# A change to a kernel

A Trainium2 kernel in Tile. Each change is traced through the code before it is run; then its result is given, and at the end why.

## The inputs

From the reference program:

~~~python
D_MODEL = 1024
BATCH = 1
SEQ = 512
DEPTH = 1
CHUNK = 64
N_META = 16
HEAD_DIM = 64
D_RW = D_MODEL // 2
H_RW = D_RW // HEAD_DIM
D_FX = D_MODEL // 2
H_FX = D_FX // HEAD_DIM
LORA_W = 64
LORA_A = 64
LORA_G = 128
D_FF = 4 * D_MODEL
QBLK = 128
C_RW = 3 * D_RW + LORA_W + LORA_A + LORA_G
C_FX = 3 * D_FX + H_FX
C_GATE = 2 * D_MODEL
C_IN = C_RW + C_FX + C_GATE
NORM_EPS = 1e-6
GN_EPS = 64e-5
DECAY_OFFSET = 0.5
kernel_name = "rwkv7_fox_gated_hybrid_trunk"
_drawn_inputs = setup_inputs
def setup_inputs(seed: int = 0) -> dict:
    key = jax.random.key(seed)
    ks = jax.random.split(key, 26)
    nrm = lambda k, shape, s: jax.random.normal(k, shape, jnp.float32) * s
    L = DEPTH
    return {
        "x": nrm(ks[0], (BATCH, SEQ, D_MODEL), 1.0),
        "meta": nrm(ks[1], (N_META, D_MODEL), 1.0),
        "norm_mix": 1.0 + nrm(ks[2], (L, D_MODEL), 0.02),
        "w_in": nrm(ks[3], (L, D_MODEL, C_IN), D_MODEL ** -0.5),
        "b_gate": nrm(ks[4], (L, C_GATE), 0.1),
        "b_f": 1.0 + nrm(ks[5], (L, H_FX), 0.5),
        "tm_mu": jax.random.uniform(ks[6], (L, C_RW), jnp.float32),
        "w0": jax.random.uniform(ks[7], (L, D_RW), jnp.float32, -4.0, 1.0),
        "w_lora_up": nrm(ks[8], (L, LORA_W, D_RW), LORA_W ** -0.5),
        "a0": nrm(ks[9], (L, D_RW), 0.1),
        "a_lora_up": nrm(ks[10], (L, LORA_A, D_RW), LORA_A ** -0.5),
        "g_lora_up": nrm(ks[11], (L, LORA_G, D_RW), LORA_G ** -0.5),
        "k_k": 0.85 + nrm(ks[12], (L, D_RW), 0.05),
        "k_a": 1.0 + nrm(ks[13], (L, D_RW), 0.05),
        "r_k": nrm(ks[14], (L, H_RW, HEAD_DIM), 0.1),
        "lnx_g": 1.0 + nrm(ks[15], (L, D_RW), 0.02),
        "lnx_b": nrm(ks[16], (L, D_RW), 0.02),
        "q_gain": 1.0 + nrm(ks[17], (L, HEAD_DIM), 0.02),
        "k_gain": 1.0 + nrm(ks[18], (L, HEAD_DIM), 0.02),
        "w_out_rw": nrm(ks[19], (L, D_RW, D_MODEL), D_RW ** -0.5),
        "w_out_fx": nrm(ks[20], (L, D_FX, D_MODEL), D_FX ** -0.5),
        "w_o": nrm(ks[21], (L, D_MODEL, D_MODEL), D_MODEL ** -0.5),
        "norm_mlp": 1.0 + nrm(ks[22], (L, D_MODEL), 0.02),
        "w_up": nrm(ks[23], (L, D_MODEL, D_FF), D_MODEL ** -0.5),
        "w_down": nrm(ks[24], (L, D_FF, D_MODEL), D_FF ** -0.5),
    }
def setup_inputs(seed=0):
    import zlib
    import numpy as np
    out = dict(_drawn_inputs(seed))
    spreads = {}
    factors = {'norm_mix': 3.954,
     'b_gate': 3.612,
     'a0': 4.921,
     'k_k': 64.0,
     'k_a': 3.592,
     'lnx_g': 186.686,
     'lnx_b': 196.254,
     'q_gain': 38.164,
     'k_gain': 38.022,
     'norm_mlp': 12.945}
    for name, (base, spread) in spreads.items():
        noise = np.random.default_rng([zlib.crc32(name.encode()), seed]).standard_normal(out[name].shape)
        drawn = base * np.exp(spread * noise) if base else spread * noise
        out[name] = __import__('jax').numpy.asarray(drawn.astype(out[name].dtype))
    for name, factor in factors.items():
        out[name] = (out[name] * factor).astype(out[name].dtype)
    return out
~~~

## The kernel

This version passes the check below.

~~~python
import math
from contextlib import ExitStack
import concourse.bass as bass
import concourse.tile as tile
from concourse import mybir
from concourse._compat import with_exitstack
F32 = mybir.dt.float32
F32R = mybir.dt.float32r
BF16 = mybir.dt.bfloat16
I32 = mybir.dt.int32
AF = mybir.ActivationFunctionType
ALU = mybir.AluOpType
AX = mybir.AxisListType
PSUM = bass.MemoryType.PSUM
DRAM = bass.MemoryType.DRAM
T = 528
NM = 16
S = 512
TP = 576
PADT = TP - T
NCH = 9
NBG = 7
HOLD = [None]*16
GB = 2
HT = T // 2
KB = 8
CDEC = math.exp(-0.5)
C_MU = 0
C_W0 = 14
C_A0 = 18
C_KK = 22
C_KA = 26
C_RK = 30
C_LG = 34
C_LB = 38
C_QG = 42
C_KG = 43
C_BG = 44
C_BF = 60
C_GN = 61
N_PAR = 69
B_LORA = 0
B_GD = 1
B_FL = 2
B_PAIR = 3
B_GATE = 3 + 24
def bc(ap, dim, n):
    shape = list(ap.shape)
    shape.insert(dim, n)
    return ap.unsqueeze(dim).to_broadcast(shape)
@with_exitstack
def kernel_body(ctx, tc, ht, x, win, par, cst, gain, lora, wout, wo, wup, wdn, out, dbg=None):
    nc = tc.nc
    dbg = dbg or {}
    mm = nc.tensor.matmul
    act = nc.scalar.activation
    V, G, A = nc.vector, nc.gpsimd, nc.scalar
    def dump(name, ap):
        if name in dbg:
            nc.sync.dma_start(dbg[name], ap)
    cp = ctx.enter_context(tc.tile_pool(name="cp", bufs=1))
    wp = ctx.enter_context(tc.tile_pool(name="wp", bufs=2))
    dr = ctx.enter_context(tc.tile_pool(name="dr", bufs=1, space=DRAM))
    xs = []
    cs = cp.tile([128, 4, 128], F32, name="cs")
    pr = cp.tile([128, N_PAR], F32, name="pr")
    ident, ones_blk, tmask, cmask = (cs[:, i, :] for i in range(4))
    pr1 = cp.tile([128, 14], F32, name="pr1")
    prh = cp.tile([128, 4, 4], F32, name="prh")
    qg8 = cp.tile([128, 1], F32, name="qg8")
    eps = cp.tile([128, 1], F32, name="eps")
    smask = cp.tile([128, NCH, 64], BF16, name="smask")
    def rsqrt(x, pool, tag, shape, iters=3):
        y = pool.tile(shape, F32, name=tag + "y", tag=tag + "y")
        w = pool.tile(shape, F32, name=tag + "w", tag=tag + "w")
        V.tensor_scalar(y.bitcast(I32), x.bitcast(I32), -0.5, float(0x5F3759DF), ALU.mult, ALU.add)
        c = 1.0
        for _ in range(iters):
            V.tensor_tensor(w, x, y, ALU.mult)
            V.tensor_tensor(w, w, y, ALU.mult)
            V.scalar_tensor_tensor(y, w, 3.0 * c * c, y, ALU.subtract, ALU.mult)
            c = -2.0 * c ** 3
        V.tensor_scalar(y, y, 1.0 / c, None, ALU.mult)
        return y
    def load_h(src, low, tag, bufs, behind=None):
        raw = wp.tile([128, 512], F32, name=tag + "raw", bufs=bufs[0])
        nc.sync.dma_start(raw, src)
        hi = wp.tile([128, 512], F32R, name=tag + "hi", bufs=bufs[1])
        lo = wp.tile([128, 512], F32R, name=tag + "lo", bufs=bufs[2])
        c = A.copy(hi, raw)
        if behind is not None:
            after(c, behind)
        low.tensor_tensor(lo, raw, hi.bitcast(F32), ALU.subtract)
        return hi, lo
    def load_w(src, low=V):
        return [load_h(src[:, 512 * j:512 * j + 512], low, "w", (3, 3, 3)) for j in range(2)]
    def wk(w, k):
        return [x[:, 128 * (k % 4):128 * (k % 4) + 128] for x in w[k // 4]]
    def after(ins, prev):
        tc.add_manual_dep(ins.ins, prev.ins.name, mybir.DependencyInfo(mybir.DependencyClass.NoSync, mybir.DependencyReason.DATA),
                          reason="one accumulation at a time")
    def pinned(prev):
        p = nc.scalar.preload_act_table_set("natural_log_exp_and_others")
        after(p, prev)
        return p
    def split(hi, lo, x):
        A.copy(hi, x)
        V.tensor_tensor(lo, x, hi.bitcast(F32), ALU.subtract)
    def passes(w, x):
        return ((w[0], x[0]), (w[0], x[1]), (w[1], x[0]))
    yp = ctx.enter_context(tc.tile_pool(name="yp", bufs=1))
    y_rw = yp.tile([128, 4, S], F32, name="y_rw")
    y_fx = yp.tile([128, 4, S], F32, name="y_fx")
    gates_d = [dr.tile([128, S], F32, name=f"gd{i}") for i in range(16)]
    with ExitStack() as st:
        up = st.enter_context(tc.tile_pool(name="up", bufs=1))
        ps = st.enter_context(tc.tile_pool(name="ps", bufs=2, space=PSUM))
        def ppj(name="ppj"):
            return ps.tile([128, 512], F32, name=name, tag="pj", bufs=2)
        def pat(name="pat"):
            return ps.tile([128, 512], F32, name=name, tag="at", bufs=2)
        def psm(name="psm"):
            return ps.tile([128, 512], F32, name=name, tag="sm", bufs=3)
        def pbg(name="pbg"):
            return ps.tile([128, 512], F32, name=name, tag="bg", bufs=1)
        uhi = up.tile([128, KB, T], F32R, name="uhi")
        ulo = up.tile([128, KB, T], F32R, name="ulo")
        U = (uhi, ulo)
        V.memset(eps, 1e-6)
        nc.scalar.preload_act_table_set("natural_log_exp_and_others")
        with tc.tile_pool(name="xp", bufs=2) as xp:
            ones = xp.tile([128, 128], F32, name="ones", bufs=1)
            V.memset(ones, 1.0)
            xt = xp.tile([128, 2, KB, HT], F32, name="xt", bufs=1)
            for t in range(2):
                for c in range(4):
                    nc.sync.dma_start(xt[:, t, 2 * c:2 * c + 2, :].rearrange("p a b -> p (a b)"), ht[t, c])
                if t == 0:
                    nc.sync.dma_start(pr, par)
                    w_first = load_w(win[B_FL], G)
            nc.sync.dma_start(cs.rearrange("p a b -> p (a b)"), cst)
            rss = []
            for t in range(2):
                pq = psm("pss")[:, :HT]
                for c in range(4):
                    sq = xp.tile([128, 2, HT], F32, name="sq", bufs=3)
                    act(sq, xt[:, t, 2 * c:2 * c + 2, :], AF.Square)
                    if c == 0:
                        acc = xp.tile([128, HT], F32, name="acc")
                        V.tensor_tensor(acc, sq[:, 0, :], sq[:, 1, :], ALU.add)
                    else:
                        for k in range(2):
                            V.tensor_tensor(acc, acc, sq[:, k, :], ALU.add)
                mm(pq, ones, acc, start=True, stop=True)
                rs = xp.tile([128, HT], F32, name="rs")
                act(rs, pq, AF.Ln, bias=eps, scale=1.0 / 1024)
                act(rs, rs, AF.Exp, scale=-0.5)
                rss.append(rs)
            for t in range(2):
                tk = slice(HT * t, HT * t + HT)
                for c in range(4):
                    for k in range(2 * c, 2 * c + 2):
                        V.scalar_tensor_tensor(xt[:, t, k, :], xt[:, t, k, :], pr[:, C_GN + k:C_GN + k + 1], rss[t], ALU.mult, ALU.mult)
                    kk = slice(2 * c, 2 * c + 2)
                    A.copy(uhi[:, kk, tk], xt[:, t, kk, :])
                    (V, G)[c % 2].tensor_tensor(ulo[:, kk, tk], xt[:, t, kk, :], uhi[:, kk, tk].bitcast(F32), ALU.subtract)
        V.tensor_scalar(pr1, pr[:, C_MU:C_MU + 14], -1.0, 1.0, ALU.mult, ALU.add)
        V.tensor_scalar(prh[:, 0, :], pr[:, C_W0:C_W0 + 4], 0.5, None, ALU.mult)
        V.tensor_scalar(prh[:, 1, :], pr[:, C_A0:C_A0 + 4], 0.5, None, ALU.mult)
        V.tensor_scalar(prh[:, 2, :], pr[:, C_KA:C_KA + 4], 0.5, None, ALU.mult)
        V.tensor_scalar(prh[:, 3, :], pr[:, C_KA:C_KA + 4], -0.5, 1.0, ALU.mult, ALU.add)
        V.tensor_scalar(qg8, pr[:, C_QG:C_QG + 1], 0.125, None, ALU.mult)
        G.memset(smask, 1.0)
        G.memset(smask[:, :, 0:1], 0.0)
        def proj(blk, evac, parts=((0, HT), (HT, T)), w=None):
            w = w or load_w(win[blk], G)
            for a0, a1 in parts:
                po = ppj("pj")[:, :a1 - a0]
                n = 0
                for k in range(KB):
                    for a, b in passes(wk(w, k), U):
                        mm(po, a, b[:, k, a0:a1], start=n == 0, stop=n == 23)
                        n += 1
                evac(po, slice(a0, a1))
        SEQ = ((NM, T),)
        rp = st.enter_context(tc.tile_pool(name="rp", bufs=1))
        def tshift(blk, dst):
            tm = rp.tile([128, 1 + T], F32, name="tm")
            V.memset(tm[:, 0:1], 0.0)
            def evac(po, sl):
                act(tm[:, sl.start + 1:sl.stop + 1], po, AF.Copy, scale=pr[:, C_MU + blk:C_MU + blk + 1])
                V.scalar_tensor_tensor(dst[:, sl], po, pr1[:, blk:blk + 1], tm[:, sl], ALU.mult, ALU.add)
            return evac
        fF = rp.tile([8, T], F32, name="fF", tag="lc")
        fF_d = dr.tile([8, T], F32, name="fF_d")
        f0 = rp.tile([8, T], F32, name="f0", tag="tha")
        f1 = rp.tile([8, T], F32, name="f1", tag="sq")
        proj(B_FL, lambda po, sl: act(f0[:, sl], po[:8], AF.Identity, bias=pr[:8, C_BF:C_BF + 1]), w=w_first)
        V.scalar_tensor_tensor(f1, f0, -1.0, f0, ALU.mult, ALU.max)
        act(f1, f1, AF.Exp, scale=-1.0)
        act(f1, f1, AF.Ln, bias=1.0)
        V.scalar_tensor_tensor(f1, f0, 0.0, f1, ALU.min, ALU.subtract)
        V.memset(f0, 1.0)
        V.tensor_tensor_scan(fF, f0, f1, 0.0, ALU.mult, ALU.add)
        nc.sync.dma_start(fF_d, fF)
        dump("F", fF)
        lhi = cp.tile([128, 2, T], F32R, name="lhi")
        llo = cp.tile([128, 2, T], F32R, name="llo")
        for blk in (B_LORA, B_GD):
            lf = rp.tile([128, TP], F32, name="lf", tag="okk")
            proj(blk, tshift(12 + blk, lf))
            if blk == B_LORA:
                act(lf[:64, :T], lf[:64, :T], AF.Tanh)
            else:
                act(lf[:, :T], lf[:, :T], AF.Tanh, scale=0.5)
                V.tensor_scalar(lf[:, :T], lf[:, :T], 0.5, 0.5, ALU.mult, ALU.add)
            split(lhi[:, blk, :], llo[:, blk, :], lf[:, :T])
        fp = st.enter_context(tc.tile_pool(name="fp", bufs=1))
        Tt = rp.tile([128, 2, NCH, 64], F32, name="Tt")
        G.memset(Tt, 0.0)
        def fox_features(p):
            def normed(blk, parts, gcol, name, aug, off):
                f = fp.tile([128, T], F32, name="ff", tag="ff")
                sq = fp.tile([128, T], F32, name="fsq", tag="fsq")
                def evac(po, sl):
                    s_ = act(sq[:, sl], po, AF.Square)
                    V.tensor_copy(f[:, sl], po)
                    pq = pat("pssq")[:, :sl.stop - sl.start]
                    mm(pq, ones_blk, sq[:, sl], start=True, stop=True)
                    pin = pinned(s_)
                    after(act(sq[:, sl], pq, AF.Ln, bias=eps, scale=1.0 / 64), pin)
                proj(blk, evac, parts)
                c0 = parts[0][0]
                act(sq[:, c0:], sq[:, c0:], AF.Exp, scale=-0.5)
                tiles = []
                for e in range(2):
                    hs = slice(64 * e, 64 * e + 64)
                    t = fp.tile([66, T - c0], F32, name=f"{name}{e}")
                    V.scalar_tensor_tensor(t[:64, :], f[hs, c0:], gcol[hs], sq[hs, c0:], ALU.mult, ALU.mult)
                    G.memset(t[64:66, :], off)
                    nc.sync.dma_start(t[aug:aug + 1, :], fF_d[2 * p + e:2 * p + e + 1, c0:])
                    tiles.append(t)
                return tiles
            b0 = B_PAIR + 6 * p
            q = normed(b0, SEQ, qg8, "qa", 64, -1.0)
            k = normed(b0 + 1, ((0, HT), (HT, T)), pr[:, C_KG:C_KG + 1], "ka", 65, 1.0)
            vf = fp.tile([128, T], F32, name="vf", tag="ff")
            proj(b0 + 2, lambda po, sl: A.copy(vf[:, sl], po))
            vt = fp.tile([128, 4, 128], F32, name="vt")
            vm = fp.tile([16, 128], F32, name="vm")
            pv = pat("pv")
            for j in range(4):
                nc.tensor.transpose(pv[:, 128 * j:128 * j + 128], vf[:, NM + 128 * j:NM + 128 * j + 128], ident)
            A.copy(vt.rearrange("p a b -> p (a b)"), pv)
            pvm = pat("pvm")
            nc.tensor.transpose(pvm[:16, :128], vf[:, :NM], ident)
            A.copy(vm, pvm[:16, :128])
            return q, k, vt, vm
        def attention(p, q, k, vt, vm):
            for i in range(4):
                n = NM + 128 * (i + 1)
                for e in range(2):
                    parts = [(0, n)] if n <= 512 else [(0, n - 256), (n - 256, n)]
                    scs, nms = [], []
                    for a, b in parts:
                        sc = pat("psc")[:, :b - a]
                        mm(sc, q[e][:, 128 * i:128 * i + 128], k[e][:, a:b], start=True, stop=True)
                        if b == n:
                            V.tensor_tensor(sc[:, b - a - 128:], sc[:, b - a - 128:], cmask, ALU.add)
                        nm = fp.tile([128, 1], F32, name="nm", bufs=4)
                        V.tensor_reduce(nm, sc, AX.X, ALU.max, negate=True)
                        scs.append(sc)
                        nms.append(nm)
                    if len(parts) == 2:
                        V.tensor_tensor(nms[0], nms[0], nms[1], ALU.min)
                    pe = fp.tile([128, T], F32, name="pe", bufs=2)
                    rsum = fp.tile([128, 2], F32, name="rsum", bufs=3)
                    for x, (a, b) in enumerate(parts):
                        act(pe[:, a:b], scs[x], AF.Exp, bias=nms[0], accum_out=rsum[:, x:x + 1])
                    if len(parts) == 2:
                        V.tensor_tensor(rsum[:, 0:1], rsum[:, 0:1], rsum[:, 1:2], ALU.add)
                    V.reciprocal(rsum[:, 0:1], rsum[:, 0:1])
                    V.tensor_scalar(pe[:, :n], pe[:, :n], rsum[:, 0:1], None, ALU.mult)
                    pt = pat("ppt")
                    ptm = pt[:16, 384:] if i < 3 else pat("ppm")[:16, :128]
                    nc.tensor.transpose(ptm, pe[:, :NM], ident)
                    for j in range(i + 1):
                        nc.tensor.transpose(pt[:, 128 * j:128 * j + 128], pe[:, NM + 128 * j:NM + 128 * j + 128], ident)
                    pT = fp.tile([128, 5, 128], F32, name="pT")
                    V.tensor_copy(pT[:, :i + 1, :].rearrange("p a b -> p (a b)"), pt[:, :128 * (i + 1)])
                    A.copy(pT[:16, 4, :], ptm)
                    hs = slice(64 * e, 64 * e + 64)
                    py = pat("py")
                    mm(py[hs, :128], vm[:, hs], pT[:16, 4, :], start=True, stop=False)
                    for j in range(i + 1):
                        mm(py[hs, :128], vt[:, j, hs], pT[:, j, :], start=False, stop=j == i)
                    A.copy(y_fx[hs, p, 128 * i:128 * i + 128], py[hs, :128])
        def v9(t):
            return t.rearrange("p (a b) -> p a b", b=64)
        def rw_prepare(g, pend):
            st_ = [Pair(2 * g + j, pend) for j in range(2)]
            for q in st_:
                q.decay()
                q.proj_k()
                q.proj_r()
                q.keys()
                q.proj_v()
                q.rows()
                q.scores()
            return [(q.L, q.Bm, q.bkT, q.ov, q.bv, q.lw) for q in st_]
        def pad(t):
            G.memset(t[:, :PADT], 0.0)
            return t[:, PADT:]
        class Pair:
            def __init__(self, p, pend):
                self.p, self.pend, self.b0 = p, pend, B_PAIR + 6 * p + 3
            def col(self, base):
                return pr[:, base + self.p:base + self.p + 1]
            def decay(self):
                p = self.p
                lw = [wp.tile([128, 2, 128], F32R, name=f"lw{i}", bufs=2) for i in range(2)]
                lraw = wp.tile([128, 512], F32, name="wraw", bufs=3)[:, :256]
                nc.sync.dma_start(lraw, lora[p])
                split(lw[0].rearrange("p a c -> p (a c)"), lw[1].rearrange("p a c -> p (a c)"), lraw)
                self.lw = lw
                def lora_up(rows, dst, bias):
                    for a0, a1 in ((0, HT), (HT, T)):
                        po = ppj("pup")[:, :HT]
                        for n, (a, b) in enumerate(passes([x[rows, 0, :] for x in lw], [x[rows, 0, a0:a1] for x in (lhi, llo)])):
                            mm(po, a, b, start=n == 0, stop=n == 2)
                        act(dst[:, a0:a1], po, AF.Tanh, bias=bias, scale=0.5)
                self.sg = sg = rp.tile([128, TP], F32, name="sg")
                sgr = pad(sg)
                lora_up(slice(0, 64), sgr, prh[:, 0, p:p + 1])
                self.tha = rp.tile([128, TP], F32, name="tha")
                lora_up(slice(64, 128), pad(self.tha), prh[:, 1, p:p + 1])
                V.tensor_scalar(sgr, sgr, 0.5, 0.5, ALU.mult, ALU.add)
                self.lc = lc = rp.tile([128, TP], F32, name="lc")
                V.tensor_tensor_scan(lc, smask.rearrange("p a b -> p (a b)"), sg, 0.0, ALU.mult, ALU.add)
                self.P = P = rp.tile([128, NCH, 64], F32, name="P")
                act(P.rearrange("p a b -> p (a b)"), lc, AF.Exp, scale=-CDEC)
                act(lc, lc, AF.Exp, scale=CDEC)
                V.tensor_copy(self.pend[:, p % 2, :], P[:, :, 63])
            def proj_k(self):
                self.okk = rp.tile([128, TP], F32, name="okk")
                proj(self.b0, tshift(3 * self.p, pad(self.okk)))
            def proj_r(self):
                self.orr = rp.tile([128, TP], F32, name="orr")
                proj(self.b0 + 1, tshift(3 * self.p + 1, pad(self.orr)))
            def proj_v(self):
                self.ov = rp.tile([128, TP], F32, name="ov", bufs=2)
                proj(self.b0 + 2, tshift(3 * self.p + 2, pad(self.ov)))
            def keys(self):
                p = self.p
                okr, thr, kp, pinv = self.okk[:, PADT:], self.tha[:, PADT:], self.sg, v9(self.lc)
                self.sq = sq = rp.tile([128, TP], F32, name="sq")
                s_ = act(sq[:, :T], okr, AF.Square, scale=self.col(C_KK))
                for hc in (slice(0, HT), slice(HT, T)):
                    pq = ppj("pkk")[:, :HT]
                    mm(pq, ones_blk, sq[:, hc], start=True, stop=True)
                    V.tensor_scalar(sq[:, hc], pq, 1e-24, None, ALU.max)
                pin = pinned(s_)
                after(act(sq[:, :T], sq[:, :T], AF.Ln), pin)
                act(sq[:, :T], sq[:, :T], AF.Exp, scale=-0.5)
                V.tensor_scalar(kp[:, PADT:], thr, prh[:, 2, p:p + 1], prh[:, 3, p:p + 1], ALU.mult, ALU.add)
                V.tensor_tensor(kp[:, PADT:], kp[:, PADT:], okr, ALU.mult)
                V.scalar_tensor_tensor(okr, okr, self.col(C_KK), sq[:, :T], ALU.mult, ALU.mult)
                kkn, kp3, tha3 = v9(self.okk), v9(kp), v9(self.tha)
                self.BK = BK = rp.tile([128, NCH, 3, 64], F32, name="BK", tag="BK")
                V.scalar_tensor_tensor(BK[:, :, 2, :], kkn, 0.5, pinv, ALU.mult, ALU.mult)
                V.scalar_tensor_tensor(BK[:, :, 0, :], tha3, 1.0, BK[:, :, 2, :], ALU.add, ALU.mult)
                A.copy(BK[:, :, 2, :], BK[:, :, 0, :])
                G.tensor_tensor(BK[:, :, 1, :], kp3, pinv, ALU.mult)
            def rows(self):
                kkn, r3, P, kp, sq = v9(self.okk), v9(self.orr), self.P, self.sg, self.sq
                self.L = []
                for e in range(2):
                    hs = slice(64 * e, 64 * e + 64)
                    l1 = rp.tile([128, NCH, 128], F32, name=f"L{e}", bufs=2)
                    V.scalar_tensor_tensor(l1[hs, :, 1:64], kkn[hs, :, 1:64], -1.0, P[hs, :, 0:63], ALU.mult, ALU.mult)
                    V.tensor_scalar(l1[hs, :, 0:1], kkn[hs, :, 0:1], -1.0, None, ALU.mult)
                    V.tensor_tensor(l1[hs, :, 64:128], r3[hs], P[hs], ALU.mult)
                    self.L.append(l1)
                G.tensor_tensor(sq[:, :S], self.orr[:, 64:], kp[:, 64:], ALU.mult)
                rkb = rp.tile([128, 128], F32, name="rkb")
                V.tensor_scalar(rkb, ones_blk, self.col(C_RK), None, ALU.mult)
                bp = ppj("pbn")
                mm(bp, rkb, sq[:, :S], start=True, stop=True)
                self.bv = bv = rp.tile([128, S], F32, name="bv", bufs=2)
                V.tensor_tensor(bv, bp, self.ov[:, 64:], ALU.mult)
                act(bv, bv, AF.Identity, bias=self.col(C_LB))
            def scores(self):
                BK, L = self.BK, self.L
                self.Bm = Bm = rp.tile([128, NCH, 128], F32, name="Bm", bufs=2)
                for c0 in range(0, NCH, 3):
                    for e in range(2):
                        hs, os = slice(64 * e, 64 * e + 64), slice(64 - 64 * e, 128 - 64 * e)
                        sp = psm("psr").rearrange("p (a b) -> p a b", b=128)
                        for j in range(3):
                            mm(sp[:, j, :], BK[hs, c0 + j, e:e + 2, :].rearrange("p a b -> p (a b)"), L[e][hs, c0 + j, :], start=True, stop=True)
                        V.tensor_tensor(Bm[hs, c0:c0 + 3, :], sp[hs, :3, :], bc(tmask[hs], 1, 3), ALU.mult)
                        V.tensor_tensor(L[e][os, c0:c0 + 3, :], sp[os, :3, :], bc(tmask[os], 1, 3), ALU.mult)
                self.bkT = bkT = rp.tile([128, 2, NCH, 64], F32, name="bkT", bufs=2)
                for c0, c1 in ((0, 3), (3, 6), (6, 9)):
                    part = BK[:, c0:c1].rearrange("p a b c -> p a (b c)")
                    G.tensor_tensor(part, part, self.P[:, c0:c1, 63:64].to_broadcast([128, c1 - c0, 192]), ALU.mult)
                    for e in range(2):
                        hs = slice(64 * e, 64 * e + 64)
                        pb = v9(psm("pbt"))
                        for c in range(c0, c1):
                            nc.tensor.transpose(pb[:, c - c0, :], BK[hs, c, e:e + 2, :].rearrange("p a b -> p (a b)"), ident[hs, hs])
                        A.copy(bkT[:, e, c0:c1, :], pb[:, :c1 - c0, :])
        def rw_inverse(Bms):
            n2 = 2 * NCH
            Ain = rp.tile([128, 32, 32], F32, name="Ain", tag="Ain")
            G.memset(Ain, 0.0)
            for qd in range(4):
                rs_ = slice(32 * qd, 32 * qd + 32)
                o = 32 * (qd % 2)
                for pr_ in range(2):
                    m_ = A.copy(Ain[rs_, :, NCH * pr_:NCH * pr_ + NCH].rearrange("p t n -> p n t"), Bms[pr_][rs_, :, o:o + 32])
            marks[f"inv{len(marks)}"] = m_
            AX_ = rp.tile([128, 2, 32, 32], F32, name="AX", tag="BK")
            At, X = AX_[:, 0], AX_[:, 1]
            V.transpose(At, Ain)
            G.memset(X, 0.0)
            G.memset(X.rearrange("p a b -> p (a b)")[:, 0:1024:33], 1.0)
            tmp = rp.tile([128, 256], F32, name="tmp", tag="yT")
            for s in range(31):
                m, w = 31 - s, s + 1
                t3 = tmp[:, :m * w].rearrange("p (a b) -> p a b", b=w)
                V.tensor_tensor(t3, At[:, s + 1:, s:s + 1].to_broadcast([128, m, w]), bc(X[:, s, :w], 1, m), ALU.mult)
                V.tensor_tensor(X[:, s + 1:, :w], X[:, s + 1:, :w], t3, ALU.add)
            Tn = At
            V.transpose(Tn, X.rearrange("p t j -> p j t"))
            TT = rp.tile([128, 32, 32], F32, name="TT", tag="Ain")
            V.transpose(TT, X)
            Tt2 = Tt.rearrange("p a b c -> p (a b) c")
            for qd in range(4):
                rs_ = slice(32 * qd, 32 * qd + 32)
                o = 32 * (qd % 2)
                A.copy(Tt2[rs_, :, o:o + 32], TT[rs_, :, :n2].rearrange("p t n -> p n t"))
            W = rp.tile([128, n2, 32], F32, name="W", tag="orr")
            for pr_ in range(2):
                pw = psm("pw")[:, :NCH * 32].rearrange("p (a b) -> p a b", b=32)
                for c in range(NCH):
                    for e in range(2):
                        r0, r1 = slice(64 * e, 64 * e + 32), slice(64 * e + 32, 64 * e + 64)
                        mm(pw[r1, c, :], Bms[pr_][r0, c, 32:64], Tn[r0, :, NCH * pr_ + c], start=True, stop=True)
                for e in range(2):
                    r1 = slice(64 * e + 32, 64 * e + 64)
                    A.copy(W[r1, NCH * pr_:NCH * pr_ + NCH], pw[r1])
            for pr_ in range(2):
                pw2 = psm("pw2")[:, :NCH * 32].rearrange("p (a b) -> p a b", b=32)
                for c in range(NCH):
                    for e in range(2):
                        r0, r1 = slice(64 * e, 64 * e + 32), slice(64 * e + 32, 64 * e + 64)
                        mm(pw2[r0, c, :], W[r1, NCH * pr_ + c, :], TT[r1, :, NCH * pr_ + c], start=True, stop=True)
                for e in range(2):
                    r0 = slice(64 * e, 64 * e + 32)
                    A.copy(Tt[r0, pr_, :, 32:64], pw2[r0])
        def rw_chain(g, pend, prs):
            y = y_rw[:, 2 * g:2 * g + 2, :].rearrange("p a (b c) -> p a b c", c=64)
            def new_uv(c):
                uv = rp.tile([128, 2, 2, 2, 64], F32, name="uv", bufs=2)
                pv = psm("pvt").rearrange("p (a b) -> p a b", b=128)
                for pr_ in range(2):
                    nc.tensor.transpose(pv[:64, pr_, :], prs[pr_][3][:, 64 * c:64 * c + 64], ident)
                for e in range(2):
                    os = slice(64 - 64 * e, 128 - 64 * e)
                    A.copy(uv[os, :, e, :, :], bc(pv[:64, :2, 64 * e:64 * e + 64], 1, 2))
                return uv
            uv = new_uv(0)
            for e in range(2):
                V.memset(uv[64 * e:64 * e + 64, 1, e, :, :], 0.0)
            hss = [slice(0, 64), slice(64, 128)]
            for c in range(NCH):
                ch = psm("pch")[:, :384].rearrange("p (a b c) -> p a b c", b=2, c=64)
                for pr_ in range(2):
                    for e, hs in enumerate(hss):
                        mm(ch[hs, 0, pr_, :], prs[pr_][0][e][:, c, :64], uv[:, 1, e, pr_, :], start=True, stop=True)
                Rs = rp.tile([128, 2, 64], F32, name="Rs", bufs=2)
                V.tensor_copy(Rs, ch[:, 0])
                for pr_ in range(2):
                    for hs in hss:
                        mm(ch[hs, 1, pr_, :], Tt[hs, pr_, c, :], Rs[hs, pr_], start=True, stop=True)
                for e, hs in enumerate(hss):
                    V.tensor_copy(uv[hs, 0, e], ch[hs, 1])
                if c < NCH - 1:
                    nxt = new_uv(c + 1)
                    for pr_ in range(2):
                        for e, hs in enumerate(hss):
                            mm(ch[hs, 2, pr_, :], prs[pr_][2][:, e, c, :], uv[:, 0, e, pr_, :], start=True, stop=True)
                    SP = rp.tile([128, 2, 64], F32, name="SP", bufs=2)
                    for e, hs in enumerate(hss):
                        G.tensor_tensor(SP[hs], uv[hs, 1, e], pend[hs, :, c:c + 1].to_broadcast([64, 2, 64]), ALU.mult)
                    for e, hs in enumerate(hss):
                        V.tensor_tensor(nxt[hs, 1, e], ch[hs, 2], SP[hs], ALU.add)
                if c > 0:
                    py = v9(psm("pyy"))
                    last = [None, None]
                    for pr_ in range(2):
                        for e, hs in enumerate(hss):
                            m1 = mm(py[hs, pr_, :], prs[pr_][0][e][:, c, 64:128], uv[:, 1, e, pr_, :], start=True, stop=False)
                            if last[e] is not None:
                                after(m1, last[e])
                            last[e] = mm(py[hs, pr_, :], prs[pr_][1][hs, c, 64:128], uv[hs, 0, e, pr_, :], start=False, stop=True)
                    A.copy(y[:, :, c - 1, :], py[:, :2, :])
                if c in (4, 8):
                    group_norm(g, y[:, :, c - 4:c, :], c - 4, prs)
                if c < NCH - 1:
                    uv = nxt
        def group_norm(g, y, c0, prs):
            st1 = rp.tile([128, 2, 4], F32, name="st1")
            V.tensor_reduce(st1, y, AX.X, ALU.add)
            V.tensor_scalar(st1, st1, 1.0 / 64, None, ALU.mult)
            V.tensor_tensor(y, y, bc(st1, 3, 64), ALU.subtract)
            ysq = rp.tile([128, 2, 4, 64], F32, name="ysq", tag="tha")
            act(ysq, y, AF.Square)
            st2 = rp.tile([128, 2, 4], F32, name="st2")
            V.tensor_reduce(st2, ysq, AX.X, ALU.add)
            V.tensor_scalar(st2, st2, 1.0 / 64, 64e-5, ALU.mult, ALU.add)
            rs = rsqrt(st2, rp, "rsg", [128, 2, 4])
            V.tensor_tensor(y, y, bc(rs, 3, 64), ALU.mult)
            for pr_ in range(2):
                p = 2 * g + pr_
                yT = rp.tile([128, 4, 64], F32, name="yT", bufs=1)
                pt = ppj("pyt").rearrange("p (a b) -> p a b", b=128)
                for i in range(4):
                    nc.tensor.transpose(pt[:64, i, :], y[:, pr_, i, :], ident)
                for e in range(2):
                    A.copy(yT[64 * e:64 * e + 64], pt[:64, :, 64 * e:64 * e + 64])
                yf = yT.rearrange("p a b -> p (a b)")
                V.scalar_tensor_tensor(yf, yf, pr[:, C_LG + p:C_LG + p + 1], prs[pr_][4][:, 64 * c0:64 * c0 + 256], ALU.mult, ALU.add)
                po = ppj("pg")[:, :256]
                lw = prs[pr_][5]
                for n, (a, b) in enumerate(passes([x[:, 1, :] for x in lw], [x[:, 1, NM + 64 * c0:NM + 64 * c0 + 256] for x in (lhi, llo)])):
                    mm(po, a, b, start=n == 0, stop=n == 2)
                V.tensor_tensor(y_rw[:, p, 64 * c0:64 * c0 + 256], yf, po, ALU.mult)
        def gates():
            for i in range(16):
                po = pbg("pg") if i < NBG or i % 3 == 0 else ppj("pg")
                n = 0
                for kh in range(2):
                    w = load_h(win[B_GATE + i][:, 512 * kh:512 * kh + 512], G, "g", (2, 2, 2), marks.get(HOLD[i]))
                    for k in range(4):
                        for a, b in passes([x[:, 128 * k:128 * k + 128] for x in w], U):
                            mm(po, a, b[:, 4 * kh + k, NM:], start=n == 0, stop=n == 23)
                            n += 1
                gt = wp.tile([128, S], F32, name="gt", bufs=1)
                act(gt, po, AF.Identity, bias=pr[:, C_BG + i:C_BG + i + 1])
                nc.sync.dma_start(gates_d[i], gt)
        marks = {}
        for g in range(2):
            pend = rp.tile([128, 2, NCH], F32, name="pend")
            prs = rw_prepare(g, pend)
            rw_inverse([x[1] for x in prs])
            ff = fox_features(2 * g)
            rw_chain(g, pend, prs)
            attention(2 * g, *ff)
            ff = fox_features(2 * g + 1)
            attention(2 * g + 1, *ff)
        gates()
        dump("y_rw", y_rw.rearrange("p a b -> p (a b)"))
        dump("y_fx", y_fx.rearrange("p a b -> p (a b)"))
    hp = ctx.enter_context(tc.tile_pool(name="hp", bufs=1))
    hres = hp.tile([128, 4, 1024], F32, name="hres")
    yhi = hp.tile([128, KB, S], F32R, name="yhi", tag="zhi")
    ylo = hp.tile([128, KB, S], F32R, name="ylo", tag="zlo")
    ps = ctx.enter_context(tc.tile_pool(name="ps2", bufs=4, space=PSUM))
    def ppo():
        return ps.tile([128, 512], F32, name="po")
    def ppd():
        return ps.tile([128, 512], F32, name="pd")
    with ExitStack() as st:
        mp = st.enter_context(tc.tile_pool(name="mp", bufs=1))
        for j, src in enumerate((y_rw, y_fx)):
            for k in range(4):
                split(yhi[:, 4 * j + k, :], ylo[:, 4 * j + k, :], src[:, k, :])
        mhi = mp.tile([128, KB, S], F32R, name="mhi")
        mlo = mp.tile([128, KB, S], F32R, name="mlo")
        for m in range(KB):
            w = load_w(wout[m])
            pp = []
            for br in range(2):
                g = mp.tile([128, S], F32, name=f"gl{br}", bufs=2)
                nc.sync.dma_start(g, gates_d[8 * br + m])
                act(g, g, AF.Tanh, scale=0.5)
                po = ppo()
                n = 0
                for k in range(4 * br, 4 * br + 4):
                    for a, b in passes(wk(w, k), (yhi, ylo)):
                        mm(po, a, b[:, k, :], start=n == 0, stop=n == 11)
                        n += 1
                V.scalar_tensor_tensor(g, g, 1.0, po, ALU.add, ALU.mult)
                pp.append(g)
            G.tensor_tensor(pp[0], pp[0], pp[1], ALU.add)
            merged = act(mhi[:, m, :], pp[0], AF.Copy, scale=0.5)
            V.scalar_tensor_tensor(mlo[:, m, :], pp[0], 0.5, mhi[:, m, :].bitcast(F32), ALU.mult, ALU.subtract)
        M = (mhi, mlo)
        wohi = mp.tile([128, KB, 512], F32R, name="wohi")
        wolo = mp.tile([128, KB, 512], F32R, name="wolo")
        gB = mp.tile([128, 1024], F32, name="gB2")
        nc.sync.dma_start(gB, gain.to_broadcast([128, 1024]))
        for i in range(4):
            nc.sync.dma_start(hres[:, i, :], x[128 * i:128 * i + 128, :])
        zhi = hp.tile([128, KB, S], F32R, name="zhi", tag="zhi")
        zlo = hp.tile([128, KB, S], F32R, name="zlo", tag="zlo")
        pin = pinned(merged)
        early = []
        for j in range(2):
            we = yp.tile([128, 2, 2, 512], F32R, name=f"we{j}", tag=("y_rw", "y_fx")[j])
            for x in range(2):
                raw = wp.tile([128, 512], F32, name="wraw", bufs=3)
                nc.sync.dma_start(raw, wup[j][:, 512 * x:512 * x + 512])
                split(we[:, x, 0, :], we[:, x, 1, :], raw)
            early.append([(we[:, x, 0, :], we[:, x, 1, :]) for x in range(2)])
        pd = [ppo() for i in range(4)]
        for b2 in range(4):
            w = load_w(wo[0, b2])
            for i, b1 in [(i, b1) for b1 in range(2) for i in range(4)] if b2 < 3 else [(i, b1) for i in range(4) for b1 in range(2)]:
                k = 2 * b2 + b1
                for n, (a, b) in enumerate(passes(M, w[b1])):
                    mm(pd[i], a[:, k, 128 * i:128 * i + 128], b, start=k == 0 and n == 0, stop=k == 7 and n == 2)
        for k in range(KB):
            raw = wp.tile([128, 512], F32, name="wraw", bufs=3)
            nc.sync.dma_start(raw, wo[1, k // 2][:, 512 * (k % 2):512 * (k % 2) + 512])
            split(wohi[:, k, :], wolo[:, k, :], raw)
        ssb = mp.tile([128, 4], F32, name="ssb")
        for i in range(4):
            hr = hres[:, i, :512]
            V.tensor_tensor(hr, hr, pd[i], ALU.add)
            xt = mp.tile([128, 1024], F32, name="xt2", bufs=2)
            act(xt[:, :512], hr, AF.Square, accum_out=ssb[:, i:i + 1])
            V.tensor_scalar(ssb[:, i:i + 1], ssb[:, i:i + 1], 1.0 / 1024, 1e-6, ALU.mult, ALU.add)
        for i in range(4):
            po = ppo()
            n = 0
            for k in range(KB):
                for a, b in passes(M, (wohi, wolo)):
                    mm(po, a[:, k, 128 * i:128 * i + 128], b[:, k, :], start=n == 0, stop=n == 23)
                    n += 1
            hr = hres[:, i, :]
            V.tensor_tensor(hr[:, 512:], hr[:, 512:], po, ALU.add)
            xt = mp.tile([128, 1024], F32, name="xt2", bufs=2)
            ss = mp.tile([128, 1], F32, name="ss2", bufs=2)
            act(xt[:, 512:], hr[:, 512:], AF.Square, accum_out=ss)
            a_ = act(ss, ss, AF.Ln, bias=ssb[:, i:i + 1], scale=1.0 / 1024)
            after(a_, pin)
            act(ss, ss, AF.Exp, scale=-0.5)
            tk = slice(128 * i, 128 * i + 128)
            for j in range(2):
                cols, kk = slice(512 * j, 512 * j + 512), slice(4 * j, 4 * j + 4)
                V.scalar_tensor_tensor(xt[:, cols], hr[:, cols], ss, gB[:, cols], ALU.mult, ALU.mult)
                pt = ppd().rearrange("p (b c) -> p b c", c=128)
                for k in range(4):
                    nc.tensor.transpose(pt[:, k, :], xt[:, 512 * j + 128 * k:512 * j + 128 * k + 128], ident)
                A.copy(zhi[:, kk, tk], pt)
                V.tensor_tensor(zlo[:, kk, tk], pt, zhi[:, kk, tk].bitcast(F32), ALU.subtract)
        dump("hres", hres.rearrange("p a b -> p (a b)"))
    Z = (zhi, zlo)
    with ExitStack() as st:
        dp = st.enter_context(tc.tile_pool(name="dp", bufs=1))
        for hh in range(2):
            fhi = dp.tile([128, 16, S], F32R, name="fhi")
            flo = dp.tile([128, 16, S], F32R, name="flo")
            F = (fhi, flo)
            def up_part(w, po, t0, t1):
                n = 0
                for k in range(KB):
                    for a, b in passes(wk(w, k), Z):
                        mm(po[:, t0:t1], a, b[:, k, t0:t1], start=n == 0, stop=n == 23)
                        n += 1
            def up_evac(b_, po):
                r = dp.tile([128, 512], F32, name="r", bufs=2)
                act(r, po, AF.Relu)
                s2 = dp.tile([128, 512], F32, name="s2", bufs=2)
                V.scalar_tensor_tensor(s2, po, 0.0, r, ALU.max, ALU.mult)
                A.copy(fhi[:, b_, :], s2)
                V.tensor_tensor(flo[:, b_, :], s2, fhi[:, b_, :].bitcast(F32), ALU.subtract)
            first = 0
            if hh == 0:
                ws, pos = early + [load_w(wup[2])], [ppo() for i in range(3)]
                for w, po in zip(ws, pos):
                    up_part(w, po, 0, 256)
                for b_ in range(3):
                    up_part(ws[b_], pos[b_], 256, 512)
                    up_evac(b_, pos[b_])
                first = 3
            for b_ in range(first, 16):
                w = load_w(wup[16 * hh + b_])
                po = ppo()
                up_part(w, po, 0, 512)
                up_evac(b_, po)
            for ch in range(2):
                pd = [ppd() for i in range(4)]
                for b2 in range(8):
                    w = load_w(wdn[hh, ch, b2])
                    for i, b1 in [(i, b1) for b1 in range(2) for i in range(4)] if b2 < 7 else [(i, b1) for i in range(4) for b1 in range(2)]:
                        b_ = 2 * b2 + b1
                        for n, (a, b) in enumerate(passes(F, w[b1])):
                            mm(pd[i], a[:, b_, 128 * i:128 * i + 128], b, start=b_ == 0 and n == 0, stop=b_ == 15 and n == 2)
                for i in range(4):
                    hr = hres[:, i, 512 * ch:512 * ch + 512]
                    V.tensor_tensor(hr, hr, pd[i], ALU.add)
                    if hh == 1:
                        nc.sync.dma_start(out[128 * i:128 * i + 128, 512 * ch:512 * ch + 512], hr)
def host_layout(x, meta, norm_mix, w_in, b_gate, b_f, tm_mu, w0, w_lora_up, a0, a_lora_up, g_lora_up, k_k, k_a, r_k,
                lnx_g, lnx_b, q_gain, k_gain, w_out_rw, w_out_fx, w_o, norm_mlp, w_up, w_down):
    import numpy as np
    def blocks(w):
        n = w.shape[1] // 128
        return w.reshape(8, 128, n, 128).transpose(2, 1, 0, 3).reshape(n, 128, 1024)
    w = w_in[0]
    rw, fx, gt = w[:, :1792], w[:, 1792:1792 + 1544], w[:, 1792 + 1544:]
    fl = np.zeros((1024, 128), w.dtype)
    fl[:, :8] = fx[:, 1536:]
    cols = [rw[:, 1536:], fl]
    for p in range(4):
        s = slice(128 * p, 128 * p + 128)
        cols += [fx[:, 512 * j:512 * j + 512][:, s] for j in (0, 1, 2)]
        cols += [rw[:, 512 * j:512 * j + 512][:, s] for j in (1, 0, 2)]
    win = blocks(np.concatenate(cols + [gt], axis=1))
    mu = tm_mu[0]
    par = []
    for p in range(4):
        for j in (1, 0, 2):
            par.append(mu[512 * j + 128 * p:512 * j + 128 * p + 128])
    par += [mu[1536:1664], mu[1664:1792]]
    for v in (w0[0], a0[0], k_k[0], k_a[0], r_k[0].reshape(-1), lnx_g[0], lnx_b[0]):
        par += list(v.reshape(4, 128))
    par += [np.concatenate([q_gain[0]] * 2), np.concatenate([k_gain[0]] * 2)]
    par += list(b_gate[0].reshape(16, 128))
    bf = np.zeros(128, b_f.dtype)
    bf[:8] = b_f[0]
    par.append(bf)
    par += list(norm_mix[0].reshape(8, 128))
    i = np.arange(128)
    tm = np.concatenate([(i[:, None] % 64) < i[None, :64], (i[:, None] % 64) <= i[None, :64]], axis=1)
    cst = np.concatenate([np.eye(128), i[:, None] // 64 == i[None, :] // 64, tm,
                          np.where(i[None, :] > i[:, None], -1e30, 0.0)], axis=1).astype(np.float32)
    wo_ = np.concatenate([w_out_rw[0], w_out_fx[0]], axis=0)
    wd = w_down[0].reshape(2, 8, 2, 128, 2, 512).transpose(0, 4, 1, 3, 2, 5).reshape(2, 2, 8, 128, 1024)
    return {
        "ht": np.concatenate([meta, x[0]], axis=0).T.reshape(4, 2, 128, 2, HT).transpose(3, 0, 2, 1, 4).reshape(2, 4, 128, 2 * HT),
        "x": x[0],
        "win": win,
        "par": np.stack(par, axis=1),
        "cst": cst,
        "gain": norm_mlp,
        "lora": np.stack([np.concatenate([w_lora_up[0], a_lora_up[0]], axis=0), g_lora_up[0]], axis=1)
        .reshape(128, 2, 4, 128).transpose(2, 0, 1, 3).reshape(4, 128, 256),
        "wout": blocks(wo_),
        "wo": w_o[0].reshape(4, 2, 128, 2, 512).transpose(3, 0, 2, 1, 4).reshape(2, 4, 128, 1024),
        "wup": blocks(w_up[0]),
        "wdn": wd,
    }
def kernel(**inputs):
    import numpy as np
    import concourse.bacc as bacc
    from concourse.bass_utils import run_bass_kernel_spmd
    packed = host_layout(**{k: np.asarray(v) for k, v in inputs.items()})
    nc = bacc.Bacc("TRN2", target_bir_lowering=False, num_devices=1)
    arrays, args = {}, []
    for name, a in packed.items():
        a = np.ascontiguousarray(a)
        arrays[f"in_{name}"] = a
        args.append(nc.dram_tensor(f"in_{name}", a.shape, mybir.dt.from_np(a.dtype), kind="ExternalInput").ap())
    out = nc.dram_tensor("out_0", (S, 1024), F32, kind="ExternalOutput").ap()
    with tile.TileContext(nc) as tc:
        kernel_body(tc, *args, out)
    r = run_bass_kernel_spmd(nc, [arrays], core_ids=[0])
    return r.results[0]["out_0"].reshape(1, S, 1024)
~~~

## The check

Each version is built for the chip and then run in the instruction-level simulator with its race detector on. The run must end, and the outputs must be finite and agree with the reference within bounds. A version can fail by a data race, a semaphore race, a deadlock, NaN or inf, wrong values, a read of memory that it has not written, or a refusal by the build. The simulator fills memory that was never written with NaN and refuses most reads of bytes that still belong to an earlier tile. Tile gives a tile its slot at its first write; tiles of one tag take their slots in the order in which the code first writes them, while other ready work may be reordered; a deadlock over slots is found when the kernel is built.

## Change 1, to the kernel above

~~~diff
--- before.py
+++ after.py
@@ -19,9 +19,15 @@
 TP = 576
 PADT = TP - T
 NCH = 9
-NBG = 7
+NBG = 11
 HOLD = [None]*16
 GB = 2
+BGB = 1
+ATB = 2
+PTB = 1
+SMB = 2
+PIPE = 1
+MRG = 1
 HT = T // 2
 KB = 8
 CDEC = math.exp(-0.5)
@@ -118,11 +124,13 @@
         def ppj(name="ppj"):
             return ps.tile([128, 512], F32, name=name, tag="pj", bufs=2)
         def pat(name="pat"):
-            return ps.tile([128, 512], F32, name=name, tag="at", bufs=2)
+            return ps.tile([128, 512], F32, name=name, tag="at", bufs=ATB)
+        def ppt(name="ppt"):
+            return ps.tile([128, 512], F32, name=name, tag="pt", bufs=PTB) if PTB else pat(name)
         def psm(name="psm"):
-            return ps.tile([128, 512], F32, name=name, tag="sm", bufs=3)
+            return ps.tile([128, 512], F32, name=name, tag="sm", bufs=SMB)
         def pbg(name="pbg"):
-            return ps.tile([128, 512], F32, name=name, tag="bg", bufs=1)
+            return ps.tile([128, 512], F32, name=name, tag="bg", bufs=BGB)
         uhi = up.tile([128, KB, T], F32R, name="uhi")
         ulo = up.tile([128, KB, T], F32R, name="ulo")
         U = (uhi, ulo)
@@ -257,44 +265,54 @@
             A.copy(vm, pvm[:16, :128])
             return q, k, vt, vm
         def attention(p, q, k, vt, vm):
-            for i in range(4):
+            def scored(i, e):
                 n = NM + 128 * (i + 1)
-                for e in range(2):
-                    parts = [(0, n)] if n <= 512 else [(0, n - 256), (n - 256, n)]
-                    scs, nms = [], []
-                    for a, b in parts:
-                        sc = pat("psc")[:, :b - a]
-                        mm(sc, q[e][:, 128 * i:128 * i + 128], k[e][:, a:b], start=True, stop=True)
-                        if b == n:
-                            V.tensor_tensor(sc[:, b - a - 128:], sc[:, b - a - 128:], cmask, ALU.add)
-                        nm = fp.tile([128, 1], F32, name="nm", bufs=4)
-                        V.tensor_reduce(nm, sc, AX.X, ALU.max, negate=True)
-                        scs.append(sc)
-                        nms.append(nm)
-                    if len(parts) == 2:
-                        V.tensor_tensor(nms[0], nms[0], nms[1], ALU.min)
-                    pe = fp.tile([128, T], F32, name="pe", bufs=2)
-                    rsum = fp.tile([128, 2], F32, name="rsum", bufs=3)
-                    for x, (a, b) in enumerate(parts):
-                        act(pe[:, a:b], scs[x], AF.Exp, bias=nms[0], accum_out=rsum[:, x:x + 1])
-                    if len(parts) == 2:
-                        V.tensor_tensor(rsum[:, 0:1], rsum[:, 0:1], rsum[:, 1:2], ALU.add)
-                    V.reciprocal(rsum[:, 0:1], rsum[:, 0:1])
-                    V.tensor_scalar(pe[:, :n], pe[:, :n], rsum[:, 0:1], None, ALU.mult)
-                    pt = pat("ppt")
-                    ptm = pt[:16, 384:] if i < 3 else pat("ppm")[:16, :128]
-                    nc.tensor.transpose(ptm, pe[:, :NM], ident)
-                    for j in range(i + 1):
-                        nc.tensor.transpose(pt[:, 128 * j:128 * j + 128], pe[:, NM + 128 * j:NM + 128 * j + 128], ident)
-                    pT = fp.tile([128, 5, 128], F32, name="pT")
-                    V.tensor_copy(pT[:, :i + 1, :].rearrange("p a b -> p (a b)"), pt[:, :128 * (i + 1)])
-                    A.copy(pT[:16, 4, :], ptm)
-                    hs = slice(64 * e, 64 * e + 64)
-                    py = pat("py")
-                    mm(py[hs, :128], vm[:, hs], pT[:16, 4, :], start=True, stop=False)
-                    for j in range(i + 1):
-                        mm(py[hs, :128], vt[:, j, hs], pT[:, j, :], start=False, stop=j == i)
-                    A.copy(y_fx[hs, p, 128 * i:128 * i + 128], py[hs, :128])
+                parts = [(0, n)] if n <= 512 else [(0, n - 256), (n - 256, n)]
+                scs, nms = [], []
+                for a, b in parts:
+                    sc = pat("psc")[:, :b - a]
+                    mm(sc, q[e][:, 128 * i:128 * i + 128], k[e][:, a:b], start=True, stop=True)
+                    if b == n:
+                        V.tensor_tensor(sc[:, b - a - 128:], sc[:, b - a - 128:], cmask, ALU.add)
+                    nm = fp.tile([128, 1], F32, name="nm", bufs=4)
+                    V.tensor_reduce(nm, sc, AX.X, ALU.max, negate=True)
+                    scs.append(sc)
+                    nms.append(nm)
+                if len(parts) == 2:
+                    V.tensor_tensor(nms[0], nms[0], nms[1], ALU.min)
+                pe = fp.tile([128, T], F32, name="pe", bufs=2)
+                rsum = fp.tile([128, 2], F32, name="rsum", bufs=3)
+                for x, (a, b) in enumerate(parts):
+                    act(pe[:, a:b], scs[x], AF.Exp, bias=nms[0], accum_out=rsum[:, x:x + 1])
+                if len(parts) == 2:
+                    V.tensor_tensor(rsum[:, 0:1], rsum[:, 0:1], rsum[:, 1:2], ALU.add)
+                V.reciprocal(rsum[:, 0:1], rsum[:, 0:1])
+                V.tensor_scalar(pe[:, :n], pe[:, :n], rsum[:, 0:1], None, ALU.mult)
+                return pe
+            def mixed(i, e, pe):
+                pt = ppt("ppt")
+                pm = pat("ppm") if i == 3 or not MRG else pt
+                ptm = pt[:16, 384:] if i < 3 else pm[:16, :128]
+                nc.tensor.transpose(ptm, pe[:, :NM], ident)
+                for j in range(i + 1):
+                    nc.tensor.transpose(pt[:, 128 * j:128 * j + 128], pe[:, NM + 128 * j:NM + 128 * j + 128], ident)
+                pT = fp.tile([128, 5, 128], F32, name="pT")
+                V.tensor_copy(pT[:, :i + 1, :].rearrange("p a b -> p (a b)"), pt[:, :128 * (i + 1)])
+                A.copy(pT[:16, 4, :], ptm)
+                hs = slice(64 * e, 64 * e + 64)
+                py = (pm[:, 128:256] if i == 3 else pm[:, 384:512]) if MRG else ppt("py")[:, :128]
+                mm(py[hs], vm[:, hs], pT[:16, 4, :], start=True, stop=False)
+                for j in range(i + 1):
+                    mm(py[hs], vt[:, j, hs], pT[:, j, :], start=False, stop=j == i)
+                A.copy(y_fx[hs, p, 128 * i:128 * i + 128], py[hs])
+            todo = [(i, e) for i in range(4) for e in range(2)]
+            ready = []
+            for i, e in todo:
+                ready.append((i, e, scored(i, e)))
+                if len(ready) > PIPE:
+                    mixed(*ready.pop(0))
+            for x in ready:
+                mixed(*x)
         def v9(t):
             return t.rearrange("p (a b) -> p a b", b=64)
         def rw_prepare(g, pend):
~~~

### Trace

1. The diff, in order.
- Constants: `NBG` goes 7 to 11. `BGB`, `ATB`, `PTB`, `SMB`, `PIPE` and `MRG` are new.
- PSUM helpers: tag `at` keeps 2 buffers, new tag `pt` has 1, `sm` drops from 3 to 2, and `bg` keeps 1.
- `attention` splits into `scored(i, e)`, which writes `psc`, `nm`, `pe` and `rsum`, and `mixed(i, e, pe)`, which writes `pt`, `ppm`, `pT` and `y_fx`.
- `py` loses its own tile: it becomes columns 384:512 of `pt` for i<3, or columns 128:256 of `ppm` for i=3.
- The driver loop runs scoring one pair ahead of mixing.

2. PSUM space. Each tile is [128, 512] F32, 2 KiB per partition, one bank. The tags now take pj 2 + at 2 + pt 1 + sm 2 + bg 1 = 8 banks. The earlier sum was 2 + 2 + 3 + 1 = 8. The Trainium skill's PSUM page gives 8 banks per partition, so the pool fits exactly. The later pool `ps2` has tags `po` and `pd` at 4 each and opens after this one closes.

3. Can tag `sm` starve with two slots? The deepest user is `rw_chain`.
- Before the loop: `new_uv(0)` takes `pvt`, copies it out and it is dead.
- Trip c=0: `pch` takes a slot. `new_uv(1)` takes `pvt`, so two are live. `pvt` dies at its two `A.copy` lines. `pch` dies at `V.tensor_tensor(nxt[hs, 1, e], ch[hs, 2], SP[hs], ALU.add)`. No `pyy` exists.
- Trip c=4: `pch`, then `pvt` for chunk 5 (two live), both dead in code order before `pyy`, which dies at the copy into `y`. `group_norm` takes `pyt` and `pg` from `ppj`.
- Trip c=8: `pch`, then `pyy`. `pch` had its last read at `V.tensor_copy(uv[hs, 0, e], ch[hs, 1])`.
The maximum is two.

4. Do the copies out of `pvt` wait on something behind them? They write `nxt`, a `uv` tile with bufs=2. For chunk c+1 the slot is that of chunk c-1, last read by trip c-1's `pyy` matmuls, which precede trip c's `pch` in the code. Nothing they need comes from a later `sm` tile, so no cycle forms.

5. Other `sm` users. `pss` is read by the Ln in the same trip. `psr` is read by two vector multiplies before the next `psr`. `pbt` is copied inside its own trip. `pw` and `pw2` are each evacuated to `W` or `Tt` at the end of their `pr_` trip. Each has one live tile in code order.

6. Tag `at`. `pssq`, `pv` and `pvm` are live one at a time. In `scored`, i=0,1,2 have n=144, 272, 400, so one part. For i=3, n=528 gives (0,272) and (272,528), hence two `psc` tiles, both held until the two Exp lines. In `mixed`, i=3 takes `ppm` alone after those tiles are dead. The maximum is 2 of 2.

7. Tag `pt`, one slot. Each `mixed` first-writes one `pt`. For i<3 its last reader is `A.copy(y_fx[...], py[hs])`, and the next `pt` waits on that. None of that reader's inputs comes from a later `pt`.

8. Pipeline and `pe` (bufs=2). First: (0,0) is scored, and `ready` has 1, which is not >1. Then (0,1) is scored, so `pe` tiles 0 and 1 are live; `mixed(0,0)` frees tile 0. Middle: (2,0) is scored in the slot of (1,0), whose `mixed` already stands before it in the code. Last: (3,1) is scored, `mixed(3,0)` runs, and the final loop runs `mixed(3,1)`. All eight pairs are mixed once, each with its own `pe`. Slots suffice. `nm` with 4 and `rsum` with 3 are used only inside `scored`; the most alive is two `nm` and one `rsum`. `pT`, one slot, is written and consumed inside one `mixed`.

9. Names. `scored` reads `q` and `k`, and `mixed` reads `vm` and `vt`, all arguments of `attention` that it does not rebind. `for x in ready` binds an `x` local to `attention`, so the kernel input `x` used for `hres` stays intact. `ppt` is defined before use. `pm` is assigned on every trip.

10. Merged bank for i<3: does `py` overwrite `ptm` before it is read? `ptm = pt[:16, 384:]` and `py` is columns 384:512, the same bytes for e=0. The first `py` matmul has rhs `pT[:16, 4, :]`, written by `A.copy(pT[:16, 4, :], ptm)`, so the read finishes first by data dependence. Transposed data at i=2 reaches column 384 exclusive, so no `pt` data column meets `py`.

11. Could the first `py` matmul run while `V.tensor_copy(pT[:, :i + 1, :]..., pt[...])` still reads that bank? By bytes they are disjoint, and the first matmul does not need those `pT` columns. The skill's PSUM page says a TensorE write beside a VectorE read of one bank and quadrant is a collision. But both accesses are to one tile, and Tile serializes same-bank accesses of two engines within a tensor. The copy precedes the matmul in the code, so the matmul waits.

12. Written bits. `start=True` on `py` clears the whole bank across quadrants 0-1 (e=0) or 2-3 (e=1). Can a `pt` transpose land after that clear and break the accumulation? `A.copy(..., ptm)` is on another engine in the same bank and follows every transpose in the code, so bank tracking puts it after them all; the `py` matmul needs that copy. The later `start=False` matmuls overlap the same bytes, so stay in order: i=0 has 1, i=2 has 3. No second group is open in the bank. Data cleared of bits is still intact and is already read.

13. i=3: `pt` is full at 512 columns; `ppm` holds `ptm` at 0:128 and `py` at 128:256, disjoint. The same chain orders copy before matmul, and V reads `pt`, another bank. `py[hs]` is [64, 128], and rows `hs` are exactly what the matmuls wrote, so the final copy reads nothing unwritten. M=64 at partition 0 or 64 keeps its column position.

14. `gates`: `pbg` serves i=0..10, 12 and 15, and `ppj` serves 11, 13, 14. Each `po` is complete and read before the next in its tag. `HOLD[i]` is None, so `marks.get` gives None as before. SBUF tags are unchanged, so space does not grow.

15. Weighing. No slot count exceeds its buffers in code order, arithmetic is unchanged, and no unwritten read appears. The riskiest new access is the `py` group inside the bank of `pt`. It is closed by `A.copy(pT[:16, 4, :], ptm)` feeding its first matmul, with same-bank ordering covering the vector copy. A pass is expected; the remaining risk is a scheduling deadlock on the tight `sm` and `pt` slots.

Verdict before the run: it passes the check (chance of passing: 90 in 100).

### Result

The version passed the check.

## Why change 1 passed

A near version deadlocked:

~~~text
DeadlockException: Deadlock detected!
Tile ppt_2108 (needed by I-2111, InstMatmult from kernel.py::297) is waiting for a slot of tag 'pt' of pool 'ps' (bufs=1); all of that tag's slots are held by ppm_2109.
Tile qa0_3469 (needed by I-3471, InstMemset from kernel.py::247) is waiting for a slot of tag 'qa0' (without tag= or offset=, a tile's tag is its name) of pool 'fp' (bufs=1); all of that tag's slots are held by qa0_2186.
Tile qa1_3473 (needed by I-3475, InstMemset from kernel.py::247) is waiting for a slot of tag 'qa1' (without tag= or offset=, a tile's tag is its name) of pool 'fp' (bufs=1); all of that tag's slots are held by qa1_2190.
[cut]
~~~

From that version to this one:

~~~diff
--- before.py
+++ after.py
@@ -23,4 +23,5 @@
 HOLD = [None]*16
 GB = 2
+BGB = 1
 ATB = 2
 PTB = 1
@@ -130,5 +131,5 @@
             return ps.tile([128, 512], F32, name=name, tag="sm", bufs=SMB)
         def pbg(name="pbg"):
-            return ps.tile([128, 512], F32, name=name, tag="bg", bufs=1)
+            return ps.tile([128, 512], F32, name=name, tag="bg", bufs=BGB)
         uhi = up.tile([128, KB, T], F32R, name="uhi")
         ulo = up.tile([128, KB, T], F32R, name="ulo")
@@ -291,5 +292,5 @@
             def mixed(i, e, pe):
                 pt = ppt("ppt")
-                pm = ppt("ppm") if i == 3 or not MRG else pt
+                pm = pat("ppm") if i == 3 or not MRG else pt
                 ptm = pt[:16, 384:] if i < 3 else pm[:16, :128]
                 nc.tensor.transpose(ptm, pe[:, :NM], ident)
~~~

The place that could most easily have broken is the i=3 trip of `mixed`, where two PSUM tiles must be alive together. `nc.tensor.transpose(ptm, pe[:, :NM], ident)` writes `pm` before the j loop first writes `pt`, although `ppt("ppt")` is called first. By the given rule, a tile gets its slot at its first write.

In the near version `pm = ppt("ppm")` drew from tag `pt` with `PTB = 1`. `ppm_2109` took the only slot. Its last uses are the `py` matmuls in columns 128:256 and the copy to `y_fx`. Those matmuls need `pT[:, j, :]`, copied from `ppt_2108`, which waits for that slot. This is the cycle in the message. The lines for `qa0_3469` and `qa1_3473` likely follow from it: the held tiles are numbered after `ppm_2109`, so they belong to the next pair, whose scores are stuck behind this attention.

Here `pm = pat("ppm")` uses tag `at` with two slots. Its earlier users at that point are the `psc` tiles of `scored(3, 1)` or older ones, and for `mixed(3, 1)` also the `ppm` of `mixed(3, 0)`. The `psc` tiles are released by `act(pe[:, a:b], scs[x], AF.Exp, ...)`, which needs from `mixed` only a `pe` slot freed by a call that stands earlier in the code; the older `ppm` is released by its own copy to `y_fx`. So `ppm` and `ppt` hold slots of different tags. For i<3 `pm` is `pt` itself, so one slot suffices. The deciding rule is slot at first write; the message confirms the holder.

On a chip. No chip run of this version is shown, and a pass in the simulator leaves that open.

The trace in hindsight. The forecast was right. Steps 6 and 7 decided it: `ppm` takes an `at` slot after the `psc` tiles are dead, and no reader of a `pt` tile depends on a later one. The trace did not note that `ppm` is written before `pt`, which is what makes the separate tag necessary.

Step 4 is false in one case: "last read by trip c-1's `pyy` matmuls". For c=1 that is trip 0, which has no `pyy` because of `if c > 0`; the last reads there are the `ch[hs, 2]` matmuls and the `SP` multiplies. The conclusion stands.

The pass settles step 15's doubt about a build deadlock on the `sm` and `pt` slots. No step rested on a left-out line.

To carry over. When a merge keeps one PSUM tile alive until an accumulation ends, check that any other tile feeding that accumulation does not need a slot of the same tag while all of that tag's slots are held, taking slots in the order of first writes rather than of the calls.
